# Attention layer with a stick-breaking branch and a top-k softmax branch

A Trainium2 kernel in raw Bass, and a series of changes to it. Each change is traced through the code, then its result is given.

The kernel projects prompt and sample rows through weight units that SP loads into two `raw` slots. For each unit ACT writes a rounded high part to `whi` with `w_high`, DVE writes the remainder to `wlo` with `w_low`, and PE multiplies high and low parts, mostly in the three `PASSES`. Project groups are copied out of PSUM by ACT and DVE and counted in `group_out`, while the attention work for eight prompt heads and one sample step runs between them in two loops of 11 steps. The first loop computes softplus, cumulated sums and exponentials, with top-k rounds on DVE beside it; the second computes a softmax under the top-k bias. Each engine runs its own program, and only counting semaphores such as `w_hi`, `w_lo`, `group_done` and `group_out` order them.

## The inputs

The reference program's inputs, by name, type and shape:

~~~text
x_prompt: float32 [1, 512, 1024]
x_sample: float32 [1, 32, 1024]
cache_a_k: float32 [1, 1, 256, 8, 64]
cache_a_v: float32 [1, 1, 256, 8, 64]
cache_idx_k: float32 [1, 1, 256, 64]
cache_b_k: float32 [1, 1, 256, 8, 64]
cache_b_v: float32 [1, 1, 256, 8, 64]
norm_g: float32 [1, 1024]
w_in: float32 [1, 1024, 6728]
q_norm_g: float32 [1, 64]
k_norm_g: float32 [1, 64]
idx_k_norm_g: float32 [1, 64]
w_a_out: float32 [1, 512, 1024]
w_b_out: float32 [1, 512, 1024]
w_o: float32 [1, 1024, 1024]
~~~

## The kernel

This version passes the check below. Parts that the changes do not touch are left out, as marked.

~~~python
from contextlib import ExitStack
import numpy as np
import concourse.bass as bass
from concourse import mybir
F32 = mybir.dt.float32
F32R = mybir.dt.float32r
BF16 = mybir.dt.bfloat16
ALU = mybir.AluOpType
ACT = mybir.ActivationFunctionType
AX = mybir.AxisListType
P = 128
D = 1024
KC = D // P
SEQ, DEC, PAST = 512, 32, 256
NT = SEQ + DEC
HALF_NT = NT // 2
H, HD = 8, 64
PAIRS = H // 2
W = H * HD
EC = W // P
CHUNK = 64
TOPK_P = min(256, SEQ // 4)
TOPK_S = min(256, (PAST + DEC) // 4)
SKEYS = PAST + DEC
KEYS = SEQ + SKEYS
EPS = 1e-6
NEG = -1e30
TAKEN = -3e38
ROT = HD // 4
HR = ROT // 2
UC = 256
XSLOT = [0, 1, 3, 4, 0]
TILES = [(0, P), (P, P), (2 * P, P), (3 * P, P), (SEQ, DEC)]
QA, KA, VA, UA, QI = (W * i for i in range(5))
KI = QI + W
WI = KI + HD
QB = WI + H
KB, VB, UB = QB + W, QB + 2 * W, QB + 3 * W
GA = QB + 4 * W
GB = GA + D
KW = HD + H
QOFF = {3: 0, 2: 512, 0: 896, 1: 1024}
KOFF = {0: 0, 1: 512, 3: 896, 2: 1024}
PACK = 1280
UNITS = [("kw", "kw"), ("qi0", "tm"), ("qi1", "tm"), ("vb0", "tm"), ("vb1", "tm"), ("kb0", "tm"),
# ... lines 46 to 48 left out
COL = {"kw": KI, "qi": QI, "vb": VB, "kb": KB, "qb": QB, "ka": KA, "qa": QA, "va": VA, "ua": UA, "ub": UB}
U = {name: i for i, (name, _) in enumerate(UNITS)}
N_PROJ = len(UNITS)
# ... lines 52 to 54 left out
GROUPS = []
FIRST_GROUP, LAST_GROUP = {}, {}
# ... lines 57 to 66 left out
BANK = []
# ... lines 68 to 70 left out
def unit_cols(u):
    kind = UNITS[u][1]
    return KC * KW if kind == "kw" else 2 * EC * P if kind == "mix" else KC * UC
def raw_count(u):
    return sum(32 if UNITS[v][1] in ("gate", "mix") else 16 for v in range(u % 2, u + 1, 2))
def sample_units(name):
    return sum(UNITS[v][1] == "tm" for v in range(U[name] + 1))
# ... lines 78 to 82 left out
ITEMS = ([("iq", p) for p in range(PAIRS)] + [("iqs", 0), ("ik", 0), ("ikx", 0)]
# ... lines 84 to 86 left out
I_ITEMS = range(0, 7)
B_ITEMS = range(7, 15)
A_ITEMS = range(15, 28)
ITEM_BANK = [3 + n - 23 if n >= 23 else n % 6 for n in range(len(ITEMS))]
ITEM_ON_ACT = [15 <= n < 23 or n % 2 == 0 for n in range(len(ITEMS))]
def by_act(n):
    return sum(ITEM_ON_ACT[:n])
def by_dve(n):
    return n - by_act(n)
SCORED = [3, 2, 1, "s"]
DOTS = [(h, b) for h in range(H) for b in SCORED]
ROUNDS = {3: TOPK_P // 8, 2: TOPK_P // 8, 1: TOPK_P // 8, "s": TOPK_S // 8}
def n_keys(b):
    return SKEYS if b == "s" else P * (b + 1)
def build(nc, x_prompt, x_sample, cache_a_k, cache_a_v, cache_idx_k, cache_b_k, cache_b_v, norm_g, w_in,
# ... lines 102 to 104 left out
    with ExitStack() as ctx:
        place = [(nc.sbuf_base + 63) // 64 * 64]
        def sb_at(name, cols, dt, at):
            return nc.alloc_sbuf_tensor_at(name, [P, cols], dt, offset=at)
        def sb(name, cols, dt=F32):
            at = place[0]
            place[0] += (4 * cols + 31) // 32 * 32
            return sb_at(name, cols, dt, at)
        def sem(name):
            return ctx.enter_context(nc.semaphore(name))
# ... lines 115 to 169 left out
        PS = ctx.enter_context(nc.psum_tensor("PS", [P, 8 * 512], F32))
# ... lines 171 to 223 left out
        def u_group(g):
            name, (f, h) = UNITS[GROUPS[g][0]][0], GROUPS[g][1]
            c = (4 if name[1] == "b" else 0) + 2 * int(name[2]) + f
            return u[:, c, HALF_NT * h:HALF_NT * (h + 1)], ps[:, BANK[g], 0:HALF_NT]
        def wview(buf, uu):
            return buf[:, uu % 2, 0:unit_cols(uu)].rearrange(
                "p (c n) -> p c n", c=2 * EC if UNITS[uu][1] == "mix" else KC)
        def rows_p(ap):
            ap = ap.rearrange("a b s h d -> (a b s) (h d)") if len(ap.shape) == 5 else ap.rearrange("a b s d -> (a b s) d")
            return ap.rearrange("(t p) n -> p t n", p=P)
        def rows_s(ap):
            return ap.rearrange("a b s h d -> (a b s) (h d)") if len(ap.shape) == 5 else ap.rearrange("a b s d -> (a b s) d")
        def cached(ap):
            return rows_p(ap)
# ... lines 238 to 248 left out
        def _(sp):
# ... lines 250 to 293 left out
            load_unit(U["kb1"])
            sp.wait_ge(group_out, LAST_GROUP[U["vb1"]] + 1)
            sp.wait_ge(sample_rows, sample_units("vb1"))
            sp.dma_start(rows_p(new_b_v_p), vals[:, 0:4, :]).then_inc(st_vb, 16)
            sp.dma_start(rows_s(new_b_v_s), vals[0:DEC, 6, :]).then_inc(st_vb, 16)
            load_unit(U["qb0"])
            load_unit(U["qb1"])
            sp.wait_ge(group_out, LAST_GROUP[U["kb1"]] + 1)
            sp.wait_ge(sample_rows, sample_units("kb1"))
            sp.dma_start(rows_p(new_b_k_p), tm[:, 0:4, 0:W]).then_inc(st_kb, 16)
# ... lines 304 to 313 left out
            load_unit(U["ua1"])
            sp.wait_ge(group_out, LAST_GROUP[U["va1"]] + 1)
            sp.wait_ge(sample_rows, sample_units("va1"))
            sp.dma_start(rows_p(new_a_v_p), vals[:, 0:4, :]).then_inc(st_va, 16)
            sp.dma_start(rows_s(new_a_v_s), vals[0:DEC, 6, :]).then_inc(st_va, 16)
# ... lines 319 to 338 left out
        def _(pe):
            PASSES = ((0, 0), (0, 1), (1, 0))
# ... lines 341 to 384 left out
            def unit(name):
                for g in range(FIRST_GROUP[U[name]], LAST_GROUP[U[name]] + 1):
                    group(g)
            unit("kw")
            group(FIRST_GROUP[U["qi0"]])
            pe.wait_ge(group_out, LAST_GROUP[U["kw"]] + 1)
            for t, (t0, n) in enumerate(TILES):
                last = pe.transpose(ps[0:n, 5, KW * t:KW * t + KW], wk[0:KW, 3, t0:t0 + n], ident[0:KW, 0:KW])
# ... lines 393 to 397 left out
            def item(n):
                kind, p = ITEMS[n]
                before = [m for m in range(n) if ITEM_BANK[m] == ITEM_BANK[n]]
                if before:
                    m = before[-1]
                    if ITEM_ON_ACT[m]:
                        pe.wait_ge(item_act, by_act(m + 1))
                    else:
                        pe.wait_ge(item_dve, by_dve(m + 1))
                bank = ps[:, ITEM_BANK[n], :]
                src = {"ik": 5 * P, "bk": P * p, "ak": W + P * p, "iq": P * p, "aq": P * p}
                if kind in src:
                    for t in range(4):
                        last = pe.transpose(bank[:, P * t:P * t + P], tm[:, t, src[kind]:src[kind] + P], ident)
                elif kind in ("iqs", "aqs"):
                    for q in range(PAIRS):
                        last = pe.transpose(bank[:, DEC * q:DEC * q + DEC], tm[0:DEC, 4, P * q:P * q + P],
                                            ident[0:DEC, 0:DEC])
                else:
                    s = src[kind[:2]]
                    stage = {"ikx": cstage_i, "bkx": cstage_b, "akx": cstage_a}[kind]
                    c = 0 if kind == "ikx" else P * p
                    for t in range(2):
                        pe.transpose(bank[:, P * t:P * t + P], stage[:, t, c:c + P], ident)
                    last = pe.transpose(bank[:, PAST:SKEYS], tm[0:DEC, 4, s:s + P], ident[0:DEC, 0:DEC])
                last.then_inc(item_done, 1)
# ... lines 424 to 444 left out
            unit("qb1")
            pe.wait_ge(group_out, LAST_GROUP[U["qb1"]] + 1)
            pe.wait_ge(item_act, by_act(B_ITEMS.stop))
            pe.wait_ge(item_dve, by_dve(B_ITEMS.stop))
# ... lines 449 to 476 left out
            def cumulate(s):
                pe.wait_ge(lm_done, s + 1)
                base = 1536 * (s % 2)
                for L in (Lhi, Llo):
                    if s < H:
                        for j in range(4):
                            nq = SEQ - P * j
                            last = pe.matmul(flat[:, base + KOFF[j]:base + KOFF[j] + nq], tri, L[:, KOFF[j]:KOFF[j] + nq],
                                             start=False, stop=True, skip_group_check=True)
                            for j2 in range(j + 1, 4):
                                n2 = SEQ - P * j2
                                o = base + KOFF[j] + P * (j2 - j)
                                last = pe.matmul(flat[:, o:o + n2], ones, L[:, KOFF[j2]:KOFF[j2] + n2],
                                                 start=False, stop=True, skip_group_check=True)
                    else:
                        for b in range(3):
                            kn = P if b < 2 else DEC
                            o = base + 256 * b
                            last = pe.matmul(flat[0:kn, o:o + 256], tri[0:kn, 0:kn], L[0:kn, 256 * b:256 * b + 256],
                                             start=False, stop=True, skip_group_check=True)
                            for b2 in range(b + 1, 3):
                                k2 = P if b2 < 2 else DEC
                                last = pe.matmul(flat[0:kn, o:o + 256], ones[0:k2, 0:kn],
                                                 L[0:k2, 256 * b2:256 * b2 + 256],
                                                 start=False, stop=True, skip_group_check=True)
                last.then_inc(c_done, 1)
            def weigh(s, probs, ready, out_ready, done, sample_col):
                pe.wait_ge(ready, s + 1)
                if s % 2 == 0 and s >= 2:
                    pe.wait_ge(out_ready, s // 2)
                if s < H:
# ... lines 508 to 523 left out
            for s in range(11):
                for part in range(2):
                    group(g)
                    g += 1
                    if part == 0 and s < 9:
                        z(s)
                if 1 <= s <= 9:
# ... lines 531 to 533 left out
            pe.wait_ge(pv_out, 5)
            for g in range(g, LAST_GROUP[U["va0"]] + 1):
                group(g)
            unit("va1")
            pe.wait_ge(k_rows, 1)
            pe.wait_ge(cache_ak_in, 16)
            for n in A_ITEMS:
                if ITEMS[n] == ("aq", 0):
                    pe.wait_ge(q_rows, 1)
                    pe.wait_ge(group_out, LAST_GROUP[U["va1"]] + 1)
                item(n)
            pe.wait_ge(sample_rows, sample_units("va1"))
            pe.wait_ge(cache_av_in, 16)
            def logits(s):
# ... lines 548 to 580 left out
            for s in range(11):
# ... lines 582 to 594 left out
                if s >= 2:
                    weigh(s - 2, wk[:, 2 + s % 2, :], pt_out, av_out, av_done,
                          lambda h, b: 512 * (h // 4) + P * b + DEC * (h % 4))
            pe.wait_ge(group_out, len(GROUPS))
            pe.wait_ge(av_out, 5)
            opart = (ohi, olo)
# ... lines 601 to 631 left out
            def out_group(g, chunks):
# ... lines 633 to 635 left out
                for c in chunks:
                    if t < 4:
                        for a, b in PASSES:
                            mm = pe.matmul(ps[0:n, g % 8, 0:UC], mpart[a][:, c, t0:t0 + n], wview(wpart[b], uu)[:, c, :],
                                           start=(c + a + b == 0), stop=(c == KC - 1 and a == 1))
                    else:
                        for b in range(2):
# ... lines 643 to 663 left out
        def _(act):
            chain = [0]
            def link(ins):
                chain[0] += 1
                ins.then_inc(act_chain, 1)
                act.wait_ge(act_chain, chain[0])
            def w_high(uu):
                act.wait_ge(raw_ready[uu % 2], raw_count(uu))
                if uu >= 2:
                    v = uu - 2
                    if v < N_PROJ:
                        act.wait_ge(group_done, LAST_GROUP[v] + 1)
                    elif UNITS[v][1] == "gate":
                        act.wait_ge(gates_done, (v - N_PROJ) // 2 + 1)
                    elif UNITS[v][1] == "mix":
                        act.wait_ge(mix_done, (v - N_PROJ) // 2 + 1)
                    else:
                        act.wait_ge(y_done, 5 * (v - N_PROJ - 2 * (D // P) + 1))
                n = unit_cols(uu)
                act.activation(whi[:, uu % 2, 0:n], raw[:, uu % 2, 0:n], ACT.Copy).then_inc(w_hi, 1)
            for t, (t0, n) in enumerate(TILES):
# ... lines 685 to 687 left out
                act.activation(wk[0:n, 2, 0:D], tm[0:n, t, :], ACT.Square, accum_out=xss[0:n, t:t + 1]).then_inc(x_sq, 1)
            w_high(0)
            for t, (t0, n) in enumerate(TILES):
                act.wait_ge(x_g, t + 1)
                act.activation(xhi[:, :, t0:t0 + n], wk[:, XSLOT[t], 0:KC * n].rearrange("p (c n) -> p c n", c=KC),
                               ACT.Copy).then_inc(x_hi, 1)
            w_high(1)
            def evacuate(g, high=True):
                uu, part = GROUPS[g]
                name = UNITS[uu][0]
                act.wait_ge(group_done, g + 1)
                bank = ps[:, BANK[g], :]
                if name[:2] == "kw":
                    ins = act.activation(wk[0:KW, 3, HALF_NT * part[1]:HALF_NT * (part[1] + 1)], bank[0:KW, 0:HALF_NT], ACT.Copy)
                elif name[:2] == "qb":
                    f, h = part
                    p = 2 * int(name[2]) + f
                    c1 = min(HALF_NT * (h + 1), SEQ) - HALF_NT * h
                    for r, hh in ((0, 2 * p), (HD, 2 * p + 1)):
                        ins = act.activation(qT[r:r + HD, hh, HALF_NT * h:HALF_NT * h + c1], bank[r:r + HD, 0:c1],
                                             ACT.Copy, scale=HD ** -0.5)
                        if c1 < HALF_NT:
                            ins = act.activation(qS[r:r + HD, hh, :], bank[r:r + HD, c1:HALF_NT], ACT.Copy, scale=HD ** -0.5)
                else:
                    t, (t0, n) = part, TILES[part]
                    c = UC * int(name[2])
                    if name[0] == "v":
                        dst = vals[0:n, t if t < 4 else 6, c:c + UC]
                    else:
                        c += W if name[:2] == "ka" else 0
                        dst = tm[0:n, t, c:c + UC]
                    if g == FIRST_GROUP[U["va0"]]:
                        act.wait_ge(st_vb, 32)
                    if g == FIRST_GROUP[U["qa0"]]:
                        act.wait_ge(st_kb, 32)
                    if g == FIRST_GROUP[U["ka0"]]:
                        act.wait_ge(st_ki, 32)
                    ins = act.activation(dst, bank[0:n, 0:UC], ACT.Copy)
                    if t == 4:
                        k = sample_units(name)
                        if k >= 2:
                            act.wait_ge(sample_rows, k - 1)
                        ins = act.activation(low_part[0:DEC, :], bank[DEC:2 * DEC, 0:UC], ACT.Copy)
                ins.then_inc(group_out, 1)
                if g == LAST_GROUP[uu] and high:
                    w_high(uu + 2)
            def evacuate_unit(name, first=0, high=True):
                for g in range(FIRST_GROUP[U[name]] + first, LAST_GROUP[U[name]] + 1):
                    evacuate(g, high)
            def item(n):
                if not ITEM_ON_ACT[n]:
                    return
                item_out(act, n).then_inc(item_act, 1)
# ... lines 741 to 754 left out
            evacuate_unit("kw")
            evacuate(FIRST_GROUP[U["qi0"]])
            act.wait_ge(kw_tr, 1)
            v = ps[:, 5, 0:5 * KW].rearrange("p (t n) -> p t n", t=5)
# ... lines 759 to 761 left out
            evacuate_unit("qi1")
            evacuate_unit("vb0", high=False)
            act.wait_ge(const_ready, 6)
            for n in I_ITEMS:
                item(n)
            w_high(U["vb0"] + 2)
            evacuate_unit("vb1")
            for n, (h, b) in enumerate(DOTS):
# ... lines 770 to 776 left out
            evacuate_unit("kb1")
            evacuate_unit("qb0", high=False)
            for n in B_ITEMS:
                item(n)
            w_high(U["qb0"] + 2)
            evacuate_unit("qb1", high=False)
            def softplus(s):
                act.wait_ge(z_done, s + 1)
                if s >= 1:
                    act.wait_ge(l_done, s)
                base = 1536 * (s % 2)
                t = wk[:, 0, :]
                spans = [(P, 0, PACK)] if s < H else [(P, 0, 512), (DEC, 512, 256)]
                for n, c, w in spans:
                    last = act.activation(t[0:n, c:c + w], flat[0:n, base + c:base + c + w], ACT.Abs)
                link(last)
                for n, c, w in spans:
                    last = act.activation(t[0:n, c:c + w], t[0:n, c:c + w], ACT.Exp, scale=-1.0)
                link(last)
                for n, c, w in spans:
                    last = act.activation(t[0:n, c:c + w], t[0:n, c:c + w], ACT.Ln, bias=1.0)
                last.then_inc(t_done, 1)
            def weights(s):
                act.wait_ge(c_done, s + 1)
                if s >= 2:
                    act.wait_ge(pv_done, s - 1)
                base = 1536 * (s % 2)
                for n, c, w in ([(P, 0, PACK)] if s < H else [(P, 0, 512), (DEC, 512, 256)]):
                    last = act.activation(wk[0:n, 3 + s % 2, c:c + w], flat[0:n, base + c:base + c + w], ACT.Exp)
                last.then_inc(a_done, 1)
            g = FIRST_GROUP[U["ka0"]]
            for s in range(11):
                for part in range(2):
                    if not (s < 2 and part):
                        evacuate(g, high=g != LAST_GROUP[U["qa1"]])
                    g += 1
                    if part == 0 and s < 9:
                        softplus(s)
                    if s == 0 and part == 0:
                        w_high(U["qb1"] + 2)
                if 1 <= s <= 9:
                    weights(s - 1)
                if s == 9:
                    w_high(U["qa1"] + 2)
            evacuate_unit("va0", 2)
            evacuate_unit("va1", high=False)
            for n in A_ITEMS:
                item(n)
            def exps(s):
                act.wait_ge(mx_done, s + 1)
                if s >= 1:
                    act.wait_ge(p_done, s)
                pr = wk[:, s % 2, :]
                parts = [(i, QOFF[i], n_keys(i)) for i in range(4)] if s < H else [(q, 512 * q, SKEYS) for q in range(2)]
                for i, c, w in parts:
                    last = act.activation(pr[:, c:c + w], pr[:, c:c + w], ACT.Exp, bias=nmx[:, i:i + 1],
                                          accum_out=esum[:, i:i + 1])
                last.then_inc(e_done, 1)
            def turned(s):
                act.wait_ge(pt_done, s + 1)
                if s >= 2:
                    act.wait_ge(av_done, s - 1)
                dst = wk[:, 2 + s % 2, :]
                if s < H:
                    last = act.activation(dst[:, 0:PACK], flat[:, 1536:1536 + PACK], ACT.Copy)
                else:
                    for q in range(2):
                        act.activation(dst[:, 512 * q:512 * q + 256], ps[:, 3 + q, 0:256], ACT.Copy)
                        last = act.activation(dst[0:DEC, 512 * q + 256:512 * q + 384], ps[0:DEC, 3 + q, 256:384], ACT.Copy)
                last.then_inc(pt_out, 1)
            g = FIRST_GROUP[U["ua0"]]
            for s in range(11):
                if s < 9:
                    exps(s)
                if s == 0:
                    w_high(U["va1"] + 2)
                if 1 <= s <= 9:
                    turned(s - 1)
                if s < H:
                    if s == 0:
                        act.wait_ge(st_ka, 32)
                    u_tile, bank = u_group(g + 1)
                    act.wait_ge(group_done, g + 2)
                    act.activation(u_tile, bank, ACT.Copy).then_inc(group_out, 1)
                    if g + 1 == LAST_GROUP[GROUPS[g + 1][0]]:
                        w_high(GROUPS[g + 1][0] + 2)
                    g += 2
            act.wait_ge(av_done, 9)
            for k in range(4):
                c = (4, 6, 0, 2)[k]
                act.activation(sgu[:, c:c + 2, :], u[:, c:c + 2, :], ACT.Sigmoid).then_inc(u_sig, 1)
            for k in range(4):
                c = (4, 6, 0, 2)[k]
                act.wait_ge(os_done, k + 1)
                act.activation(ohi[:, c:c + 2, :], oT[:, c:c + 2, :], ACT.Copy).then_inc(o_hi, 1)
            for d in range(D // P):
                act.wait_ge(gates_done, d + 1)
                if d == 0:
                    act.wait_ge(o_lo, 4)
                else:
                    act.wait_ge(mixed, d)
                for f in range(2):
                    last = act.activation(sg[:, f, :].rearrange("p (a n) -> p a n", a=2),
                                          ps[:, 2 * f:2 * f + 2, 0:HALF_NT], ACT.Sigmoid)
                last.then_inc(gates_sig, 1)
                w_high(N_PROJ + 2 * d + 2)
                act.wait_ge(mixed, d + 1)
                act.activation(mhi[:, d, :], sg[:, 2, :], ACT.Copy).then_inc(m_hi, 1)
                w_high(N_PROJ + 2 * d + 3)
            for o in range(D // UC):
                if o >= 1 and o + 1 < D // UC:
                    w_high(N_PROJ + 2 * (D // P) + o + 1)
                g = 5 * o + 4
                act.wait_ge(y_done, g + 1)
# ... lines 891 to 894 left out
        def _(dve):
            chain = [0]
            def link(ins):
                chain[0] += 1
                ins.then_inc(dve_chain, 1)
                dve.wait_ge(dve_chain, chain[0])
            def w_low(uu):
                dve.wait_ge(w_hi, uu + 1)
                n = unit_cols(uu)
                dve.tensor_tensor(wlo[:, uu % 2, 0:n], raw[:, uu % 2, 0:n], whi[:, uu % 2, 0:n].bitcast(F32),
                                  ALU.subtract).then_inc(w_lo, 1)
            def x_scale(t):
                t0, n = TILES[t]
                dve.wait_ge(x_rs, t + 1)
                dve.tensor_scalar(tm[0:n, t, :], tm[0:n, t, :], xrs[0:n, t:t + 1], None, ALU.mult).then_inc(x_scaled, 1)
            def x_gain(t):
                t0, n = TILES[t]
                dve.wait_ge(x_tr, t + 1)
                if t == 4:
                    dve.wait_ge(x_lo_pool, 1)
                src = flat[:, 1024 * (t % 2):1024 * (t % 2) + D].rearrange("p (c n) -> p c n", c=KC)[:, :, 0:n]
                dst = wk[:, XSLOT[t], 0:KC * n].rearrange("p (c n) -> p c n", c=KC)
                dve.tensor_tensor(dst, src, gx.unsqueeze(2).to_broadcast([P, KC, n]), ALU.mult).then_inc(x_g, 1)
            def x_low(t):
                t0, n = TILES[t]
                dve.wait_ge(x_hi, t + 1)
                src = wk[:, XSLOT[t], 0:KC * n].rearrange("p (c n) -> p c n", c=KC)
                dve.tensor_tensor(xlo[:, :, t0:t0 + n], src, xhi[:, :, t0:t0 + n].bitcast(F32), ALU.subtract).then_inc(x_lo, 1)
            x_scale(0)
            x_scale(1)
            dve.wait_ge(gx_in, 16)
            x_gain(0)
            x_scale(2)
            x_gain(1)
            x_scale(3)
            x_gain(2)
            x_scale(4)
            w_low(0)
            x_low(1)
            x_gain(3)
            x_gain(4)
            x_low(3)
            x_low(4)
            dve.wait_ge(const_in, 64)
            for uu in range(1, 4):
                w_low(uu)
            def rotate(x, tt):
                n, T, nh = x.shape[0], x.shape[1], x.shape[2]
                a = rot[0:n, 0, 0:T * nh * ROT].rearrange("p (t h r) -> p t h r", t=T, h=nh)
                b = rot[0:n, 1, 0:T * nh * ROT].rearrange("p (t h r) -> p t h r", t=T, h=nh)
                def table(c0, c1):
                    return rope[0:n, tt, c0:c1].unsqueeze(2).to_broadcast([n, T, nh, c1 - c0])
                dve.tensor_tensor(a, x[:, :, :, 0:ROT], table(0, ROT), ALU.mult)
                dve.tensor_tensor(b[:, :, :, 0:HR], x[:, :, :, HR:ROT], table(ROT, ROT + HR), ALU.mult)
                link(dve.tensor_tensor(b[:, :, :, HR:ROT], x[:, :, :, 0:HR], table(ROT + HR, 2 * ROT), ALU.mult))
                link(dve.tensor_tensor(x[:, :, :, 0:ROT], a, b, ALU.add))
            def heads(n, t0, t1, c, nh):
                return tm[0:n, t0:t1, c:c + HD * nh].rearrange("p t (h d) -> p t h d", h=nh)
            dve.wait_ge(kw_out, 1)
            dve.wait_ge(const_ready, 6)
            dve.tensor_scalar(wis[:, 0:4, :], tm[:, 0:4, W + HD:W + KW], float(H) ** -0.5, None, ALU.mult)
            link(dve.tensor_scalar(wis[0:DEC, 4:5, :], tm[0:DEC, 4:5, W + HD:W + KW], float(H) ** -0.5, None, ALU.mult))
            for t, (t0, n) in enumerate(TILES):
                ki = tm[0:n, t, W:W + HD]
# ... lines 959 to 965 left out
            link(last)
            dve.wait_ge(group_out, LAST_GROUP[U["qi1"]] + 1)
            dve.wait_ge(sample_rows, sample_units("qi1"))
            rotate(heads(P, 0, 4, 0, H + 1), slice(0, 4))
# ... lines 970 to 974 left out
            def item(n):
                if ITEM_ON_ACT[n]:
                    return
                kind, p = ITEMS[n]
                dve.wait_ge(item_done, n + 1)
                bank = ps[:, ITEM_BANK[n], :]
                if kind in ("iq", "aq"):
                    dve.tensor_copy(qT[0:HD, 2 * p, 0:SEQ], bank[0:HD, :])
                    last = dve.tensor_copy(qT[HD:P, 2 * p + 1, 0:SEQ], bank[HD:P, :])
                elif kind in ("iqs", "aqs"):
                    v = bank[:, 0:PAIRS * DEC].rearrange("p (c n) -> p c n", c=PAIRS)
                    dve.tensor_copy(qS[0:HD, 0:H:2, :], v[0:HD])
                    last = dve.tensor_copy(qS[HD:P, 1:H:2, :], v[HD:P])
                elif kind in ("ik", "bk", "ak"):
                    last = dve.tensor_copy(kT[:, p, 0:SEQ], bank)
                else:
                    last = dve.tensor_copy(kT[:, p, SEQ:KEYS], bank[:, 0:SKEYS])
                last.then_inc(item_dve, 1)
            w_low(4)
            dve.wait_ge(const_ready, 6)
            for n in I_ITEMS:
                item(n)
            w_low(5)
            w_low(6)
            def scores(b):
                return bias_s[0:DEC, :] if b == "s" else bias[:, QOFF[b]:QOFF[b] + n_keys(b)]
            for n, (h, b) in enumerate(DOTS):
# ... lines 1002 to 1004 left out
                if h == 0:
                    dve.tensor_scalar(scores(b), r, w, None, ALU.mult).then_inc(acc_done, 1)
                else:
                    dve.wait_ge(acc_done, n - 3)
# ... lines 1009 to 1016 left out
            def topk_round(r):
                live = [b for b in SCORED if r < ROUNDS[b]]
                for k, what in enumerate(("max", "take")):
                    for b in live:
                        if b in last_step:
                            dve.wait_ge(topk_step, last_step[b])
                        m = DEC if b == "s" else P
                        t8 = top[0:m, SCORED.index(b), :]
                        if k == 0:
                            ins = dve.max(t8, scores(b))
                        else:
                            ins = dve.match_replace(scores(b), t8, scores(b), TAKEN)
                        ins.then_inc(topk_step, 1)
                        steps[0] += 1
                        last_step[b] = steps[0]
            def topk_end():
                dve.wait_ge(topk_step, steps[0])
                for b in SCORED:
                    last = dve.tensor_scalar(scores(b), scores(b), 0.9 * TAKEN, NEG, ALU.is_gt, ALU.mult)
                last.then_inc(bias_done, 1)
            rounds = iter(range(ROUNDS[3]))
            for uu in (7, 8):
                w_low(uu)
                for _ in range(10 - uu):
                    topk_round(next(rounds))
            for n in B_ITEMS:
                item(n)
            w_low(9)
            for _ in range(2):
                topk_round(next(rounds))
            def norm_sums(c, half, ss):
                h0, w = 4 * half, W // 2
                for t, (t0, n) in enumerate(TILES):
                    v = tm[0:n, t, c + w * half:c + w * half + w]
                    sq = square[0:n, w * (t % 2):w * (t % 2) + w]
                    link(dve.tensor_tensor(sq, v, v, ALU.mult))
                    last = dve.tensor_reduce(nss[0:n, t, h0:h0 + 4], sq.rearrange("p (h d) -> p h d", h=4), AX.X, ALU.add)
                    if t % 2:
                        link(last)
                link(last)
                dve.sem_inc(ss, 1)
            def half_heads(n, t0, t1, c, half):
                return heads(n, t0, t1, c + half * W // 2, 4)
# ... lines 1060 to 1066 left out
            def norm_gain(c, half, a):
                for n, t0, t1 in ((P, 0, 4), (DEC, 4, 5)):
                    v = half_heads(n, t0, t1, c, half)
                    gain = gk[0:n, a, :].unsqueeze(1).unsqueeze(1).to_broadcast([n, t1 - t0, 4, HD])
                    last = dve.tensor_tensor(v, v, gain, ALU.mult)
                link(last)
            def norm_rotate(c, rows):
                rotate(heads(P, 0, 4, c, H), slice(0, 4))
                rotate(heads(DEC, 4, 5, c, H), slice(4, 5))
                dve.sem_inc(rows, 1)
            def spans(s):
                return [(P, 0, PACK)] if s < H else [(P, 0, 512), (DEC, 512, 256)]
            def softplus_sum(s):
                dve.wait_ge(t_done, s + 1)
                if s >= 1:
                    dve.wait_ge(c_done, s)
                base = 1536 * (s % 2)
                for n, c, w in ([(P, 0, PACK)] if s < H else [(P, 0, 512), (DEC, 512, 256)]):
                    last = dve.scalar_tensor_tensor(wk[0:n, 1, c:c + w], flat[0:n, base + c:base + c + w], 0.0,
                                                    wk[0:n, 0, c:c + w], ALU.max, ALU.add)
                last.then_inc(l_done, 1)
                dve.wait_ge(l_done, s + 1)
                for n, c, w in spans(s):
                    last = dve.tensor_copy(Lhi[0:n, c:c + w], wk[0:n, 1, c:c + w])
                last.then_inc(lh_done, 1)
            def weighed(s, done, out, c):
                dve.wait_ge(done, s + 1)
                if s < H:
                    dve.tensor_copy(oT[:, c + s // 2, 0:SEQ], ps[:, 6, :]).then_inc(out, 1)
                else:
                    dve.tensor_copy(oT[:, c:c + PAIRS, SEQ:NT],
                                    ps[:, 6, 0:PAIRS * DEC].rearrange("p (c n) -> p c n", c=PAIRS)).then_inc(out, 1)
            g = FIRST_GROUP[U["ka0"]]
            for s in range(11):
                if s < 2:
                    t = GROUPS[g + 1][1]
                    if s == 0:
                        dve.wait_ge(st_ki, 32)
                    dve.wait_ge(group_done, g + 2)
                    dve.tensor_copy(tm[:, t, W:W + UC], ps[:, BANK[g + 1], 0:UC]).then_inc(group_out, 1)
                if s < 9:
                    softplus_sum(s)
                if s == 0:
                    w_low(U["qb1"] + 2)
                for _ in range(2):
                    if g <= LAST_GROUP[U["qa1"]] and g == LAST_GROUP[GROUPS[g][0]]:
                        w_low(GROUPS[g][0] + 2)
                    g += 1
                if s >= 2 and (s % 2 or s - 2 == H):
                    weighed(s - 2, pv_done, pv_out, 4)
                if s < 5:
                    for _ in range(1 if s < 1 else 2):
                        topk_round(next(rounds))
                if s == 5:
                    topk_end()
                if s == 5:
                    dve.wait_ge(group_out, LAST_GROUP[U["ka1"]] + 1)
                    dve.wait_ge(sample_rows, sample_units("ka1"))
                    norm_sums(W, 0, nk_ss)
                    norm_sums(W, 1, nk_ss)
                if s == 7:
                    norm_scale(W, 0, nk_rs)
                    norm_scale(W, 1, nk_rs)
                if s == 8:
                    norm_gain(W, 0, 1)
                    norm_gain(W, 1, 1)
                if s == 9:
                    norm_rotate(W, k_rows)
            dve.wait_ge(group_out, LAST_GROUP[U["qa1"]] + 1)
            dve.wait_ge(sample_rows, sample_units("qa1"))
            norm_sums(0, 0, nq_ss)
            norm_sums(0, 1, nq_ss)
            for half in range(2):
                norm_scale(0, half, nq_rs)
                norm_gain(0, half, 0)
            norm_rotate(0, q_rows)
            w_low(U["va0"] + 2)
            for n in A_ITEMS:
                item(n)
            def masked(s):
                dve.wait_ge(lg_done, s + 1)
                if s >= 2:
                    dve.wait_ge(pt_done, s - 1)
                if s >= 1:
                    dve.wait_ge(e_done, s)
                if s == H:
                    dve.wait_ge(bias_rep, 64)
# ... lines 1154 to 1162 left out
                k = len(parts)
                dve.tensor_scalar(nmx[:, 0:k], mx[:, 0:k], -1.0, None, ALU.mult).then_inc(mx_done, 1)
            def normed(s):
                dve.wait_ge(e_done, s + 1)
                pr = wk[:, s % 2, :]
                parts = [(i, QOFF[i], n_keys(i)) for i in range(4)] if s < H else [(q, 512 * q, SKEYS) for q in range(2)]
                link(dve.reciprocal(rsum[:, 0:len(parts)], esum[:, 0:len(parts)]))
                for i, c, w in parts:
                    last = dve.tensor_scalar(pr[:, c:c + w], pr[:, c:c + w], rsum[:, i:i + 1], None, ALU.mult)
                last.then_inc(p_done, 1)
            g = FIRST_GROUP[U["ua0"]]
            for s in range(11):
                if s < 9:
                    masked(s)
                if s < H:
                    if s == 0:
                        dve.wait_ge(st_ka, 32)
                    u_tile, bank = u_group(g)
                    dve.wait_ge(group_done, g + 1)
                    dve.tensor_copy(u_tile, bank).then_inc(group_out, 1)
                if s < 9:
                    normed(s)
                if s == 0:
                    w_low(U["va1"] + 2)
                if s < H:
                    if g + 1 == LAST_GROUP[GROUPS[g + 1][0]]:
                        w_low(GROUPS[g + 1][0] + 2)
                    g += 2
                if s >= 2 and (s % 2 or s - 2 == H):
                    weighed(s - 2, av_done, av_out, 0)
            for k in range(4):
                c = (4, 6, 0, 2)[k]
                dve.wait_ge(ou_done, k + 1)
                dve.wait_ge(u_sig, k + 1)
                dve.tensor_tensor(oT[:, c:c + 2, :], oT[:, c:c + 2, :], sgu[:, c:c + 2, :], ALU.mult).then_inc(os_done, 1)
            for k in range(4):
                c = (4, 6, 0, 2)[k]
                dve.wait_ge(o_hi, k + 1)
                dve.tensor_tensor(olo[:, c:c + 2, :], oT[:, c:c + 2, :], ohi[:, c:c + 2, :].bitcast(F32),
                                  ALU.subtract).then_inc(o_lo, 1)
            for d in range(D // P):
                w_low(N_PROJ + 2 * d + 2)
                dve.wait_ge(mix_done, d + 1)
                dve.wait_ge(gates_sig, d + 1)
                for f in range(2):
# ... lines 1208 to 1215 left out
                dve.tensor_tensor(mlo[:, d, :], sg[:, 2, :], mhi[:, d, :].bitcast(F32), ALU.subtract).then_inc(m_lo, 1)
                w_low(N_PROJ + 2 * d + 3)
            dve.wait_ge(res_in, 32)
            for g in range(20):
# ... lines 1220 to 1228 left out
                ins.then_inc(y_out, 1)
                if t == 4 and o + 2 < D // UC:
                    w_low(N_PROJ + 2 * (D // P) + o + 2)
        @block.gpsimd
        def _(pool):
# ... lines 1234 to 1244 left out
            def inverse_root(out, sums, n, width, cols):
                link(pool.tensor_scalar(sums, sums, 1.0 / n, EPS, ALU.mult, ALU.add))
                return pool.tensor_tensor(out, sums, halves[0:sums.shape[0], 0:cols] if width is None else width, ALU.pow)
            for t, (t0, n) in enumerate(TILES):
                pool.wait_ge(x_sq, t + 1)
                inverse_root(xrs[0:n, t:t + 1], xss[0:n, t:t + 1], D, None, 1).then_inc(x_rs, 1)
            for t, (t0, n) in enumerate(TILES):
                if t in (0, 2):
# ... lines 1253 to 1271 left out
            def add_sample(name):
                pool.wait_ge(group_out, LAST_GROUP[U[name]] + 1)
                c = UC * int(name[2])
                if name[0] == "v":
# ... lines 1276 to 1281 left out
            pool.wait_ge(ki_ss, 1)
            link(inverse_root(nrs[:, 0:4, 0], nss[:, 0:4, 0], HD, None, 4))
            inverse_root(nrs[0:DEC, 4:5, 0], nss[0:DEC, 4:5, 0], HD, None, 1).then_inc(ki_rs, 1)
            for name in ("qi1", "vb0", "vb1", "kb0", "kb1"):
                add_sample(name)
# ... lines 1287 to 1296 left out
            def spans(s):
                return [(P, 0, PACK)] if s < H else [(P, 0, 512), (DEC, 512, 256)]
# ... lines 1299 to 1305 left out
            for s in range(10):
                for _ in range(2):
                    if g <= LAST_GROUP[U["qa1"]]:
                        if g == LAST_GROUP[GROUPS[g][0]]:
                            add_sample(UNITS[GROUPS[g][0]][0])
                        g += 1
                if s < 9:
# ... lines 1313 to 1317 left out
            add_sample("va0")
            add_sample("va1")
            pool.wait_ge(group_out, len(GROUPS))
            pool.wait_ge(pv_out, 5)
            for k in range(4):
# ... lines 1323 to 1325 left out
                pool.tensor_tensor(oT[:, c:c + 2, :], oT[:, c:c + 2, :], u[:, c:c + 2, :], ALU.mult).then_inc(ou_done, 1)
            pool.wait_ge(group_done, len(GROUPS))
            pool.wait_ge(m_lo, D // P)
            pool.tensor_copy(xst[:, :, 0:DEC], mhi[:, :, SEQ:NT].bitcast(F32))
            pool.tensor_copy(xst[:, :, DEC:2 * DEC], mlo[:, :, SEQ:NT].bitcast(F32)).then_inc(m_st, 1)
_INS = ["x_prompt", "x_sample", "cache_a_k", "cache_a_v", "cache_idx_k", "cache_b_k", "cache_b_v", "norm_g", "w_in",
        "q_norm_g", "k_norm_g", "idx_k_norm_g", "w_a_out", "w_b_out", "w_o", "rope_const"]
_OUTS = [(1, SEQ, D), (1, DEC, D),
         (1, 1, SEQ, H, HD), (1, 1, SEQ, H, HD), (1, 1, SEQ, HD), (1, 1, SEQ, H, HD), (1, 1, SEQ, H, HD),
         (1, 1, DEC, H, HD), (1, 1, DEC, H, HD), (1, 1, DEC, HD), (1, 1, DEC, H, HD), (1, 1, DEC, H, HD)]
def rope_tables():
# ... lines 1337 to 1340 left out
    pos[4, 0:DEC] = PAST + np.arange(DEC, dtype=np.float32)
    ang = pos[:, :, None] * freq[None, None, :].astype(np.float32)
    cos, sin = np.cos(ang), np.sin(ang)
    table = np.concatenate([cos, cos, -sin, sin], axis=-1).astype(np.float32)
    return np.ascontiguousarray(table.transpose(1, 0, 2))
def kernel(**inputs):
    import concourse.bacc as _bacc
    from concourse.bass_utils import run_bass_kernel_spmd as _run
    nc = _bacc.Bacc("TRN2", target_bir_lowering=False, num_devices=1)
    arrays, args = {}, []
    for name in _INS:
# ... lines 1352 to 1360 left out
        args.append(nc.dram_tensor(f"in_{name}", a.shape, mybir.dt.from_np(a.dtype), kind="ExternalInput").ap())
    for i, shape in enumerate(_OUTS):
        args.append(nc.dram_tensor(f"out_{i}", shape, F32, kind="ExternalOutput").ap())
# ... lines 1364 to 1367 left out
~~~

## The check

Each version is built for the chip and then run in the instruction-level simulator with its race detector on. The run must end, and the outputs must be finite and agree with the reference within bounds. A version can fail by a data race (a PSUM bank conflict among them), a semaphore race, a deadlock, NaN or inf, wrong values, a read of memory that it has not written, or a refusal by the build. The simulator fills memory that was never written with NaN and refuses most reads of bytes that still belong to an earlier tile.

## Change 1, to the kernel above

~~~diff
--- before.py
+++ after.py
@@ -858,8 +858,6 @@
                     u_tile, bank = u_group(g + 1)
                     act.wait_ge(group_done, g + 2)
                     act.activation(u_tile, bank, ACT.Copy).then_inc(group_out, 1)
-                    if g + 1 == LAST_GROUP[GROUPS[g + 1][0]]:
-                        w_high(GROUPS[g + 1][0] + 2)
                     g += 2
             act.wait_ge(av_done, 9)
             for k in range(4):
@@ -1037,7 +1035,7 @@
             rounds = iter(range(ROUNDS[3]))
             for uu in (7, 8):
                 w_low(uu)
-                for _ in range(10 - uu):
+                for _ in range(3):
                     topk_round(next(rounds))
             for n in B_ITEMS:
                 item(n)
@@ -1115,7 +1113,7 @@
                 if s >= 2 and (s % 2 or s - 2 == H):
                     weighed(s - 2, pv_done, pv_out, 4)
                 if s < 5:
-                    for _ in range(1 if s < 1 else 2):
+                    for _ in range(1 if s < 2 else 2):
                         topk_round(next(rounds))
                 if s == 5:
                     topk_end()
~~~

The change removes the `w_high` call that followed ACT's `u_tile` evacuation, and moves one top-k round on DVE from step 1 of the `ka`/`qa` loop to before `B_ITEMS`. Two things are to be checked: whether the `topk_round` calls before `topk_end` still draw exactly `ROUNDS[3]` values from `rounds`, and whether `w_hi` reaches the count for which each later `w_low` waits.

`ROUNDS[3]` is `TOPK_P // 8`, which is 128 // 8 = 16. The calls are now 3 for each of `uu` 7 and 8, 2 after `w_low(9)`, 1 at each of steps 0 and 1, and 2 at each of steps 2 to 4. The sum is 6 + 2 + 2 + 6 = 16, all on DVE and all before `topk_end`, so this place holds.

The removed call was the one for units 17 to 20. ACT converts unit 16 at step 0 of the last attention loop, which leaves `w_hi` at 17. DVE keeps `w_low(GROUPS[g + 1][0] + 2)`: at step 1 `g + 1` is 73, the last group of `ua0`, so `w_low(17)` waits for 18.

ACT's next `w_high` stands behind `act.wait_ge(av_done, 9)`, and ACT stops earlier, in `exps(2)`, on `mx_done` 3. That increment belongs to DVE's `masked(2)`, behind `w_low(17)`. DVE's copy of group 74 is in step 2 as well, so `group_out` stays at 74 and PE cannot get 75; SP cannot get `w_lo` 18. Every engine waits.

Verdict: it deadlocks.

Result: the version deadlocked.

~~~text
DeadlockException: Deadlock detected!
simulate(): machine quiescent with 41 timeline(s) still parked — deadlock:
  core 0 I-174: parked on SemWait { wait: SyncWait { sync_type: semaphore, id: 117, ant_name: Some("w_lo"), wait_mode: sem_ge_imm, wait_value: Some(18), wait_reg: None }, receive_overhead_ns: 0 }
  core 0 I-2726: parked on DeviceAcquire { device: Engine { engine: PE, component: WAIT_STAGE }, role: OTHER, parts: DeviceParts { mask: 65535, mode: 0 } }
  core 0 I-2726: parked on SemWait { wait: SyncWait { sync_type: semaphore, id: 131, ant_name: Some("group_out"), wait_mode: sem_ge_imm, wait_value: Some(75), wait_reg: None }, receive_overhead_ns: 29 }
  core 0 I-2727: parked on DeviceAcquire { device: Engine { engine: PE, component: WAIT_STAGE }, role: OTHER, parts: DeviceParts { mask: 65535, mode: 0 } }
[cut]
~~~

## Change 2, to the kernel above

~~~diff
--- before.py
+++ after.py
@@ -848,8 +848,8 @@
             for s in range(11):
                 if s < 9:
                     exps(s)
-                if s == 0:
-                    w_high(U["va1"] + 2)
+                if s % 2 == 0 and s < 10:
+                    w_high(U["va1"] + 2 + s // 2)
                 if 1 <= s <= 9:
                     turned(s - 1)
                 if s < H:
~~~

The change makes ACT call `w_high` at steps 0, 2, 4, 6 and 8 of its last attention loop, where it was called at step 0, and keeps the call after the `u_tile` evacuation. Two things are to be checked: whether each unit is converted into `whi` exactly once, and whether a `w_hi` count of `uu + 1` still means that unit `uu` is in its slot.

The call kept after the `u_tile` evacuation fires at groups 73, 77, 81 and 85, in steps 1, 3, 5 and 7, for units 17 to 20. The new line calls `w_high` for unit 16 at step 0 and for units 17 to 20 at steps 2, 4, 6 and 8. Units 17 to 20 are therefore each converted twice.

The first `w_high(17)` takes `w_hi` to 18, which releases DVE's `w_low(17)` in its step 1. That takes `w_lo` to 18 and frees `raw` slot 1 for unit 19. ACT's second `w_high(17)` follows `exps(2)`, which waits for `mx_done` 3 from `masked(2)`, itself behind `w_low(17)`. It reads `raw` slot 1 after waiting only for `raw_count(17)`, 9 × 16 = 144, and for group 73. Neither orders it against SP's DMA of unit 19 into that slot, so the read races with the write.

The repeat also raises `w_hi` to 19, unit 18's count, while `whi` slot 0 holds unit 16. `w_low(18)` would use that in DVE's step 3, after the raced read.

Verdict: it fails with a data race.

Result: the version failed with a data race.

~~~text
RaceCondition: Single-core race (core 0)
READ(raw_51) without proper synchronization with prior op WRITE(raw_51) that updates raw_ready1 to 160, but this READ only waited on raw_ready1 >= 144. The prior op is SDMA packets on HWDGE queue of SP (qSPDynamicHW) engines 0,1,2,3,4,5,6,7,8,9,10,11,12,13,14,15 (#49 on engine 0).
Prior Instruction I-174 :  SP DMACopy wait:S[w_lo]>=18 out=[dt.float32@raw_51_set+2048:[[4096, 128], [256, 8], [1, 128]]] in=[dt.float32@in_w_in_set+4680:[[6728, 128], [861184, 8], [1, 128]]] queue=qSPDynamicHW mode=Copy oob_is_err=True cce_op=AluOpType.bypass single_packet=False ant_dge_precooked=True  update:S[raw_ready1]+=16
[cut]
~~~

## Change 3, to the kernel above

~~~diff
--- before.py
+++ after.py
@@ -805,10 +805,13 @@
                     last = act.activation(wk[0:n, 3 + s % 2, c:c + w], flat[0:n, base + c:base + c + w], ACT.Exp)
                 last.then_inc(a_done, 1)
             g = FIRST_GROUP[U["ka0"]]
+            due = None
             for s in range(11):
                 for part in range(2):
                     if not (s < 2 and part):
-                        evacuate(g, high=g != LAST_GROUP[U["qa1"]])
+                        evacuate(g, high=False)
+                    if g == LAST_GROUP[GROUPS[g][0]]:
+                        due = GROUPS[g][0] + 2
                     g += 1
                     if part == 0 and s < 9:
                         softplus(s)
@@ -816,8 +819,9 @@
                         w_high(U["qb1"] + 2)
                 if 1 <= s <= 9:
                     weights(s - 1)
-                if s == 9:
-                    w_high(U["qa1"] + 2)
+                if due is not None:
+                    w_high(due)
+                    due = None
             evacuate_unit("va0", 2)
             evacuate_unit("va1", high=False)
             for n in A_ITEMS:
@@ -848,8 +852,8 @@
             for s in range(11):
                 if s < 9:
                     exps(s)
-                if s == 0:
-                    w_high(U["va1"] + 2)
+                if s % 2 == 0 and s < 10:
+                    w_high(U["va1"] + 2 + s // 2)
                 if 1 <= s <= 9:
                     turned(s - 1)
                 if s < H:
@@ -858,8 +862,6 @@
                     u_tile, bank = u_group(g + 1)
                     act.wait_ge(group_done, g + 2)
                     act.activation(u_tile, bank, ACT.Copy).then_inc(group_out, 1)
-                    if g + 1 == LAST_GROUP[GROUPS[g + 1][0]]:
-                        w_high(GROUPS[g + 1][0] + 2)
                     g += 2
             act.wait_ge(av_done, 9)
             for k in range(4):
@@ -1108,10 +1110,6 @@
                     softplus_sum(s)
                 if s == 0:
                     w_low(U["qb1"] + 2)
-                for _ in range(2):
-                    if g <= LAST_GROUP[U["qa1"]] and g == LAST_GROUP[GROUPS[g][0]]:
-                        w_low(GROUPS[g][0] + 2)
-                    g += 1
                 if s >= 2 and (s % 2 or s - 2 == H):
                     weighed(s - 2, pv_done, pv_out, 4)
                 if s < 5:
@@ -1132,6 +1130,10 @@
                     norm_gain(W, 1, 1)
                 if s == 9:
                     norm_rotate(W, k_rows)
+                for _ in range(2):
+                    if g <= LAST_GROUP[U["qa1"]] and g == LAST_GROUP[GROUPS[g][0]]:
+                        w_low(GROUPS[g][0] + 2)
+                    g += 1
             dve.wait_ge(group_out, LAST_GROUP[U["qa1"]] + 1)
             dve.wait_ge(sample_rows, sample_units("qa1"))
             norm_sums(0, 0, nq_ss)
@@ -1182,11 +1184,9 @@
                     dve.tensor_copy(u_tile, bank).then_inc(group_out, 1)
                 if s < 9:
                     normed(s)
-                if s == 0:
-                    w_low(U["va1"] + 2)
+                if s % 2 == 0 and s < 10:
+                    w_low(U["va1"] + 2 + s // 2)
                 if s < H:
-                    if g + 1 == LAST_GROUP[GROUPS[g + 1][0]]:
-                        w_low(GROUPS[g + 1][0] + 2)
                     g += 2
                 if s >= 2 and (s % 2 or s - 2 == H):
                     weighed(s - 2, av_done, av_out, 0)
~~~

The change moves the `w_high` and `w_low` calls of both attention loops to later points, using `due` on ACT and even steps in the second loop. Two things are to be checked: whether ACT and DVE each convert every unit exactly once and in unit order, and whether no wait passed before a moved call depends on PE work that needs that call's `w_hi` or `w_lo`.

On ACT `due` is set at groups 44, 49, 54 and 59 and consumed at the end of steps 2, 4, 7 and 9, giving units 11 to 14. The loop ends at group 61, so unit 15 still comes from `evacuate_unit("va0", 2)`; units 16 to 20 follow at steps 0, 2, 4, 6 and 8. DVE calls `w_low` for 11 to 14 at the ends of the same steps, then 15, then 16 to 20 at the same even steps. Each unit is converted once and in order, and `g` advances only after the copies of steps 0 and 1 have used it.

`w_high(uu)` waits for the last group of unit `uu - 2`, already issued in that step or earlier. Units 11 to 14 are first needed at groups 50, 55, 60 and 65, in steps 5, 7, 10 and after the loop; units 17 and 18 at groups 78 and 82, in steps 4 and 6. Before its call ACT passes `weights(s - 1)`, fed by DVE's previous step, or `exps(s)`, fed by `masked(s)`, which precedes `w_low` in DVE's step. No circle forms.

Verdict: it passes the check.

Result: the version passed the check.

## Change 4, on top of change 3

~~~diff
--- before.py
+++ after.py
@@ -862,6 +862,8 @@
                     u_tile, bank = u_group(g + 1)
                     act.wait_ge(group_done, g + 2)
                     act.activation(u_tile, bank, ACT.Copy).then_inc(group_out, 1)
+                    if g + 1 == LAST_GROUP[GROUPS[g + 1][0]]:
+                        w_high(GROUPS[g + 1][0] + 2)
                     g += 2
             act.wait_ge(av_done, 9)
             for k in range(4):
@@ -931,7 +933,6 @@
             x_scale(3)
             x_gain(2)
             x_scale(4)
-            w_low(0)
             x_low(1)
             x_gain(3)
             x_gain(4)
~~~

The change adds a `w_high` call after ACT's `u_tile` evacuation at each unit's last group, and deletes `w_low(0)` from DVE's opening sequence. Two things are to be checked: whether `w_lo` and `wlo` slot 0 still give PE the low part of unit 0 before it is read, and whether each unit of the last attention loop is converted by `w_high` exactly once.

`w_low(0)` wrote `wlo` slot 0 for unit 0 and made the first increment of `w_lo`. DVE's next calls come from `for uu in range(1, 4)`. `w_low(1)` waits for `w_hi` 2, which `w_high(0)` and `w_high(1)` supply without waiting for any group. It writes slot 1 and takes `w_lo` to 1, the count that stood for unit 0.

Slot 0 is now first written by `w_low(2)`, which waits for `w_hi` 3. `w_high(2)` waits for `group_done` at `LAST_GROUP[0] + 1`, so that write can only follow PE's work on unit 0. PE's first unit is `unit("kw")`, and `PASSES` holds the pair `(0, 1)`, high input with low weight. PE therefore reads `wlo` slot 0 before anything has written it.

In the last attention loop the added call converts units 17 to 20 at steps 1, 3, 5 and 7, and the even-step line converts them again at steps 2, 4, 6 and 8. That is a second fault, but it lies far behind PE's first unit.

Verdict: it reads memory that it has not written, or goes out of bounds.

Result: the version read memory that it had not written, or went out of bounds.

~~~text
RuntimeError: Attempt to read data for sbuf tensor wlo_53 (id: 10) accessed memory that's uninitialized
~~~

## Change 5, on top of change 3

~~~diff
--- before.py
+++ after.py
@@ -852,8 +852,8 @@
             for s in range(11):
                 if s < 9:
                     exps(s)
-                if s % 2 == 0 and s < 10:
-                    w_high(U["va1"] + 2 + s // 2)
+                if s == 0:
+                    w_high(U["va1"] + 2)
                 if 1 <= s <= 9:
                     turned(s - 1)
                 if s < H:
~~~

The change makes ACT call `w_high` only at step 0 of its last attention loop, where it was called at steps 0, 2, 4, 6 and 8. Two things are to be checked: whether every unit from `U["va1"] + 3` to `U["va1"] + 6` still has a `w_high` call, and whether `w_hi` reaches the counts for which DVE's `w_low` calls at steps 2 to 8 wait.

ACT's last attention loop now holds one call, `w_high(U["va1"] + 2)` for unit 16 at step 0. The version it starts from has no call after the `u_tile` evacuation, so units 17 to 20, which are `U["va1"] + 3` to `U["va1"] + 6`, have lost their only conversions. ACT's next `w_high` is `w_high(N_PROJ + 2 * d + 2)`, unit 21, behind `act.wait_ge(av_done, 9)`.

`w_hi` thus stands at 17. DVE still calls `w_low(U["va1"] + 2 + s // 2)` at even steps. In step 2, after `masked(2)`, the copy of group 74 and `normed(2)`, `w_low(17)` waits for 18. ACT finishes step 2 with group 75, which makes `group_out` 76, and stops in `exps(3)` on `mx_done` 4.

That increment belongs to DVE's `masked(3)`, behind `w_low(17)`: DVE waits for ACT and ACT for DVE. The copy of group 76 is also in DVE's step 3, so PE cannot get `group_out` 77, and SP cannot get the `w_lo` 18 that `w_low(17)` would have made. Nothing moves again.

Verdict: it deadlocks.

Result: the version deadlocked.

~~~text
DeadlockException: Deadlock detected!
simulate(): machine quiescent with 41 timeline(s) still parked — deadlock:
  core 0 I-174: parked on SemWait { wait: SyncWait { sync_type: semaphore, id: 117, ant_name: Some("w_lo"), wait_mode: sem_ge_imm, wait_value: Some(18), wait_reg: None }, receive_overhead_ns: 0 }
  core 0 I-2798: parked on DeviceAcquire { device: Engine { engine: PE, component: WAIT_STAGE }, role: OTHER, parts: DeviceParts { mask: 65535, mode: 0 } }
  core 0 I-2798: parked on SemWait { wait: SyncWait { sync_type: semaphore, id: 131, ant_name: Some("group_out"), wait_mode: sem_ge_imm, wait_value: Some(77), wait_reg: None }, receive_overhead_ns: 29 }
  core 0 I-2799: parked on DeviceAcquire { device: Engine { engine: PE, component: WAIT_STAGE }, role: OTHER, parts: DeviceParts { mask: 65535, mode: 0 } }
[cut]
~~~
